# A change to a kernel

A Trainium2 kernel in raw Bass. Each change is traced through the code before it is run; then its result is given, and at the end why.

## The inputs

From the reference program:

~~~python
D_MODEL = 2048
BATCH = 1
SEQ = 1024
DEPTH = 1
CHUNK = 64
Q_BLOCK = 128
N_MIXERS = 4
BRANCH = D_MODEL
EPS = 1e-6
NEG_INF = -1e30
DIFF_V_DIM = 256
DIFF_HEADS = BRANCH // DIFF_V_DIM
DIFF_QK_DIM = DIFF_V_DIM // 2
BAND_HEAD_DIM = 64
BAND_HEADS = BRANCH // BAND_HEAD_DIM
BAND_PAST_CHUNKS = 8
BAND_PAST = BAND_PAST_CHUNKS * CHUNK
BAND_LEN = BAND_PAST + CHUNK
REL_CLIP = 256
FOX_HEAD_DIM = 128
FOX_HEADS = BRANCH // FOX_HEAD_DIM
POOL_WINDOWS = (2, 4, 8, 16)
POOL_GROUP = BRANCH // len(POOL_WINDOWS)
kernel_name = "hybrid_interleaved_streaming_encoder"
_drawn_inputs = setup_inputs
def setup_inputs(seed: int = 0) -> dict:
    key = jax.random.key(seed)
    ks = jax.random.split(key, 24)
    f32 = jnp.float32
    def nrm(k, shape, scale):
        return jax.random.normal(k, shape, f32) * scale
    D, W = D_MODEL, BRANCH
    return {
        "x": nrm(ks[0], (BATCH, SEQ, D), 1.0),
        "c": nrm(ks[1], (BATCH, D), 1.0),
        "ada_w": nrm(ks[2], (DEPTH, D, 3 * D), 0.5 * D ** -0.5),
        "ada_b": nrm(ks[3], (DEPTH, 3 * D), 0.02),
        "norm_pre": 1.0 + nrm(ks[4], (DEPTH, D), 0.05),
        "norm_post": 1.0 + nrm(ks[5], (DEPTH, D), 0.05),
        "diff_w_in": nrm(ks[6], (D, 4 * W), D ** -0.5),
        "diff_w_out": nrm(ks[7], (W, D), W ** -0.5),
        "diff_lambda_q1": nrm(ks[8], (DIFF_QK_DIM,), 0.1),
        "diff_lambda_k1": nrm(ks[9], (DIFF_QK_DIM,), 0.1),
        "diff_lambda_q2": nrm(ks[10], (DIFF_QK_DIM,), 0.1),
        "diff_lambda_k2": nrm(ks[11], (DIFF_QK_DIM,), 0.1),
        "diff_subln": 1.0 + nrm(ks[12], (DIFF_V_DIM,), 0.05),
        "band_w_in": nrm(ks[13], (D, 4 * W), D ** -0.5),
        "band_w_out": nrm(ks[14], (W, D), W ** -0.5),
        "band_rel_bias": nrm(ks[15], (BAND_HEADS, 2 * REL_CLIP + 1), 0.5),
        "fox_w_in": nrm(ks[16], (D, 4 * W + FOX_HEADS), D ** -0.5),
        "fox_w_out": nrm(ks[17], (W, D), W ** -0.5),
        "fox_forget_bias": 2.0 + nrm(ks[18], (FOX_HEADS,), 0.5),
        "pool_w_in": nrm(ks[19], (D, 2 * W), D ** -0.5),
        "pool_w_out": nrm(ks[20], (W, D), W ** -0.5),
        "pool_group_w": nrm(ks[21], (len(POOL_WINDOWS), POOL_GROUP, POOL_GROUP), POOL_GROUP ** -0.5),
        "pool_scale": 1.0 + nrm(ks[22], (W,), 0.1),
    }
def setup_inputs(seed=0):
    import zlib
    import numpy as np
    out = dict(_drawn_inputs(seed))
    spreads = {}
    factors = {'norm_pre': 3.249,
     'norm_post': 3.669,
     'diff_lambda_q1': 6.293,
     'diff_lambda_k1': 8.0,
     'diff_lambda_q2': 6.444,
     'diff_lambda_k2': 5.28,
     'diff_subln': 4.149}
    for name, (base, spread) in spreads.items():
        noise = np.random.default_rng([zlib.crc32(name.encode()), seed]).standard_normal(out[name].shape)
        drawn = base * np.exp(spread * noise) if base else spread * noise
        out[name] = __import__('jax').numpy.asarray(drawn.astype(out[name].dtype))
    for name, factor in factors.items():
        out[name] = (out[name] * factor).astype(out[name].dtype)
    return out
~~~

## The kernel

This version passes the check below. Parts that the changes do not touch are left out, as marked.

~~~python
from contextlib import ExitStack
import concourse.bass as bass
from concourse import mybir
F32 = mybir.dt.float32
F32R = mybir.dt.float32r
ALU = mybir.AluOpType
ACT = mybir.ActivationFunctionType
AX = mybir.AxisListType
P = 128
EPS = 1e-6
LAMBDA_INIT = 0.8 - 0.6
MASKED = -1e30
CHUNK = 64
def build(nc, x, c, ada_w, ada_b, norm_pre, norm_post, w_in, w_out, lq1, lk1, lq2, lk2, subln, out):
    _, SEQ, D = x.shape
    VD = subln.shape[0]
    HEADS = D // VD
    KT = D // P
    TT = SEQ // P
    HALF = SEQ // 2
    HT = HALF // P
    UK = 4
    UNITS = KT // UK
    COLS = 8
    FIRST = 3
    QKSCALE = float(lq1.shape[0]) ** -0.5
    TG = D // P
    AC = 512
    SUBS = 4
    SR = TG // SUBS
    MCH = 2 * D // AC
    GCH = D // AC
    NB = SEQ // P
    AHEAD = 4
    OT = 2 * KT
    OUT = [(o, j) for j in range(UNITS - 1) for o in range(4)] + [(o, UNITS - 1) for o in range(4)]
    OUT += [(o, j) for o in range(4, OT) for j in range(UNITS)]
# ... lines 38 to 43 stand in the diff
    with ctx:
        def sem(name):
            return ctx.enter_context(nc.semaphore(name))
        base = [nc.sbuf_base]
        def at(name, shape, dt, where=None):
            size = 4
            for n in shape[1:]:
                size *= n
# ... lines 52 to 58 left out
        hT_hi = at("hT_hi", [P, KT, SEQ], F32R)
        hT_lo = at("hT_lo", [P, KT, SEQ], F32R)
        x_tok = at("x_tok", [P, KT, TT, P], F32, hT_hi_at)
        ident = at("ident", [P, P], F32)
        mhalf = at("mhalf", [P, TT], F32)
        w0_raw = at("w0_raw", [P, 2, 2, FIRST * P], F32, [base[0]])
        w_raw = at("w_raw", [P, 4, UK, P], F32)
        w_hi = at("w_hi", [P, 2, UK, P], F32R)
        w_lo = at("w_lo", [P, 2, UK, P], F32R)
        e_at = [base[0]]
        ev = at("ev", [P, 2, 2, HALF], F32R)
        evf = at("evf", [P, 2, HALF], F32)
        gpb = at("gpb", [P, D], F32, e_at)
        yT = at("yT", [P, 2, HALF], F32, e_at)
# ... lines 73 to 75 left out
        yrs = at("yrs", [P, HT], F32)
# ... lines 77 to 80 left out
        cols = at("cols", [P, P], F32)
# ... lines 82 to 86 left out
        mod = at("mod", [P, 3 * KT], F32)
        gpT = at("gpT", [P, P], F32)
# ... lines 89 to 126 left out
        x_sb = at("x_sb", [P, HT, D], F32, e_at)
        hT_lo_at = [hT_hi_at[0]]
        yx = at("yx", [P, KT, SEQ], F32, hT_lo_at)
        x_late = at("x_late", [P, KT, SEQ], F32, [hT_base])
        for used in (s_at, a_at, e_at):
            assert used[0] <= nc.sbuf_usable_end, (used[0], nc.sbuf_usable_end)
        ps = ctx.enter_context(nc.psum_tensor("ps", [P, 8, HALF], F32))
        SC, VX, OB = 4, 6, 7
# ... lines 135 to 140 left out
        oz_dr = dram("oz_dr", [2, KT, P, SEQ])
# ... lines 142 to 152 left out
        acc_ok, acc_used, mod_mm, mod_ok = sem("acc_ok"), sem("acc_used"), sem("mod_mm"), sem("mod_ok")
# ... lines 154 to 156 left out
        gp_ok, gp_mm, gp_cp, gp_st = sem("gp_ok"), sem("gp_mm"), sem("gp_cp"), sem("gp_st")
        w_hi_ok, w_split, w_used = sem("w_hi_ok"), sem("w_split"), sem("w_used")
        proj_done, ev_hi_ok, ev_done = sem("proj_done"), sem("ev_hi_ok"), sem("ev_done")
        oz7_ok, y_moved = sem("oz7_ok"), sem("y_moved")
# ... lines 161 to 168 left out
        oT_done, ozf_ok, oz_hi_ok, oz_ok, oz_st = (sem("oT_done"), sem("ozf_ok"), sem("oz_hi_ok"),
                                                   sem("oz_ok"), sem("oz_st"))
        oz_ld = [sem(f"oz_ld{i}") for i in range(2 * UNITS)]
        gpb_in, xh_in = sem("gpb_in"), sem("xh_in")
        out_done, yT_ok, yx_done, y_ok, yss_ok = (sem("out_done"), sem("yT_ok"), sem("yx_done"),
                                                  sem("y_ok"), sem("yss_ok"))
        yms_ok, yr1, yrs_ok, fin, out_st = sem("yms_ok"), sem("yr1"), sem("yrs_ok"), sem("fin"), sem("out_st")
# ... lines 176 to 179 left out
        R_B, R_PRE, R_POST, R_SUB, R_LAM = 0, 3 * KT, 4 * KT, 5 * KT, 5 * KT + 2
# ... lines 181 to 183 left out
        USED0 = (HEADS * COLS - FIRST) * (UNITS - 1)
# ... lines 185 to 190 left out
        def _(sp):
# ... lines 192 to 218 left out
            def store(h, cc, half):
                G, part, m = h * COLS + cc, cc // 2, cc % 2
                tok = slice(half * HALF, (half + 1) * HALF)
                if part == 2:
# ... lines 223 to 225 left out
                    for s in range(2):
                        last = sp.dma_start(dst[:, :, s, m * P:(m + 1) * P], src[:, :, s])
                        last.then_inc(stored[half], 16)
# ... lines 229 to 238 left out
            def load_qk(h, qb):
                a = h * NB + qb
                if qb == 0:
                    for half in range(2):
                        sp.wait_ge(stored[half], (h * COLS + 4) * 32)
                if not isinstance(a, int) or a > 0:
                    sp.wait_ge(s_done, a * 2)
                tok = slice(qb * P, (qb + 1) * P)
                hd = bass.ds(h * 4, 4)
                sp.dma_start(q_sb[:, :, :].bitcast(F32), q_dr[hd, :, tok].rearrange("s p n -> p s n")).then_inc(q_ld, 16)
                sp.dma_start(k_sb[:, :, tok].bitcast(F32), k_dr[hd, :, tok].rearrange("s p n -> p s n")).then_inc(k_ld, 16)
# ... lines 250 to 265 left out
            def store_oz(h, qb):
                a = h * NB + qb
                sp.wait_ge(oz_ok, a + 1)
                for s in range(2):
                    sp.dma_start(oz_dr[s, bass.ds(h * 2, 2), :, qb * P:(qb + 1) * P].rearrange("m p n -> p m n"),
                                 oz[:, s].bitcast(F32)).then_inc(oz_st, 16)
            def head_steps(h, first):
                for cc in range(COLS):
# ... lines 274 to 285 left out
                    load_qk(*((h - 1, cc + 1) if cc + 1 < NB else (h, 0)))
            for r in range(SUBS):
# ... lines 288 to 291 left out
            for i in range(1, MCH):
                for r in range(SUBS):
                    load_ada(i * SUBS + r)
                    if r == 1:
                        load_w0(i)
            sp.wait_ge(w0_l, MCH)
            for j in range(UNITS):
                load_w(0, FIRST, j)
            g = 0
            for cc in range(FIRST, COLS):
                for j in range(UNITS):
                    if g < GCH * SUBS:
                        load_ada(MCH * SUBS + g)
                        g += 1
                    if cc + 1 < COLS:
                        load_w(0, cc + 1, j)
                    else:
                        load_w(1, 0, j)
                    if j == 1 and cc == FIRST:
                        for c0 in range(FIRST):
                            for half in range(2):
                                store(0, c0, half)
# ... lines 314 to 322 stand in the diff
            LH = HEADS - 1
            def load_wo(u):
                if u < len(OUT):
                    o, j = OUT[u]
                    ct = o % KT
# ... lines 328 to 333 stand in the diff
                        load_w(LH, cc + 1, j)
                    else:
                        load_wo(j)
                nxt(0)
# ... lines 338 to 355 stand in the diff
                for i in range(3):
                    for _ in range(SLOTS[qb][i]):
                        load_wo(u)
# ... lines 359 to 372 stand in the diff
                            sp.wait_ge(gp_st, 16)
                            sp.dma_start(gpb[:, :], gp_dr.rearrange("k p -> (k p)")[None, :].to_broadcast([P, D])).then_inc(gpb_in, 16)
                    if i == 1:
                        if qb == 0:
                            store_oz(LH - 1, NB - 1)
# ... lines 378 to 417 stand in the diff
            nc.gpsimd.memset(ident[:, :], 0.0).then_inc(consts, 1)
            pool.wait_ge(consts, 2)
            nc.gpsimd.affine_select(out=ident[:, :], in_=ident[:, :], compare_op=ALU.not_equal, fill=1.0,
                                    base=0, pattern=[[-1, P]], channel_multiplier=1).then_inc(consts, 1)
            nc.gpsimd.memset(mhalf[:, :], -0.5).then_inc(consts, 1)
            nc.gpsimd.memset(mcol[0:1, :].bitcast(F32), 0.0).then_inc(consts, 1)
            nc.gpsimd.memset(mrow[0:1, :].bitcast(F32), 0.0).then_inc(consts, 1)
# ... lines 425 to 430 left out
            for t in range(TT):
                col = slice(t, t + 1)
                pool.wait_ge(x_sq, t + 1)
                nc.gpsimd.tensor_scalar(rsx[:, col], ssx[:, col], 1.0 / D, EPS, ALU.mult, ALU.add).then_inc(x_ms, 1)
# ... lines 435 to 441 left out
            for k in range(KT):
                for half in range(2):
                    tok = slice(half * HALF, (half + 1) * HALF)
                    pool.wait_ge(h_hi, 2 * k + half + 1)
                    nc.gpsimd.tensor_tensor(hT_lo[:, k, tok], h32[:, k % 2, tok], hT_hi[:, k, tok].bitcast(F32),
# ... lines 447 to 449 left out
            def out_factor(a):
                pool.wait_ge(sq_done, a + 1)
                nc.gpsimd.tensor_tensor(oms[:, :], oss[:, :], inv_vd[:, :], ALU.mult).then_inc(pl_mean, 1)
                pool.wait_ge(pl_mean, a + 1)
                nc.gpsimd.tensor_tensor(oms[:, :], oms[:, :], eps_c[:, :], ALU.add).then_inc(pl_ms, 1)
# ... lines 455 to 459 left out
                nc.gpsimd.tensor_tensor(ofac[:, :], orr[:, :], rinv[:, 0:1], ALU.mult).then_inc(fac_ok, 1)
# ... lines 461 to 463 left out
            for half in range(2):
                pool.wait_ge(yms_ok, half + 1)
                nc.gpsimd.tensor_scalar(yrs[:, :], yms[:, :], 1.0 / D, EPS, ALU.mult, ALU.add).then_inc(yr1, 1)
                pool.wait_ge(yr1, half + 1)
                nc.gpsimd.tensor_tensor(yrs[:, :], yrs[:, :], mhalf[:, 0:HT], ALU.pow).then_inc(yrs_ok, 1)
        @block.scalar
        def _(act):
# ... lines 471 to 478 left out
            for t in range(TT):
                if t == 1:
                    act.wait_ge(lam_mm, 1)
                    A(lam[:, 0:2], ps[:, OB, P:P + 2], ACT.Exp).then_inc(lam_e, 1)
# ... lines 483 to 488 left out
            def h_tile(k):
                act.wait_ge(mod_ok, k // 2 + 1)
                for half in range(2):
                    n = 2 * k + half
                    tok = slice(half * HALF, (half + 1) * HALF)
# ... lines 494 to 496 left out
                    A(h32[:, k % 2, tok], ps[:, VX], ACT.Identity,
                      scale=mod[:, KT + k:KT + k + 1], bias=mod[:, k:k + 1]).then_inc(h_ok, 1)
                    act.wait_ge(h_ok, n + 1)
                    A(hT_hi[:, k, tok], h32[:, k % 2, tok], ACT.Copy).then_inc(h_hi, 1)
# ... lines 501 to 519 left out
            def evict(h, cc):
                G, part = h * COLS + cc, cc // 2
                for half in range(2):
                    if part == 2:
                        continue
                    early = isinstance(h, int) and h == 0 and cc < FIRST
                    if early and cc:
                        act.wait_ge(proj_done, FIRST * 2)
                    elif early:
                        act.wait_ge(proj_done, half + 1)
                    else:
                        act.wait_ge(proj_done, G * 2 + half + 1)
                        act.wait_ge(stored[half], G * 32)
                    src = ps[:, bank_of(h, cc, half)]
                    if part == 3:
                        A(evf[:, half], src, ACT.Tanh, scale=0.5).then_inc(ev_hi_ok, 1)
                    else:
                        dst = ev0[:, cc - 1, half, 0] if early and cc else ev[:, half, 0]
                        A(dst, src, ACT.Copy, scale=QKSCALE if part == 0 else 1.0).then_inc(ev_hi_ok, 1)
            def v_high(h, cc, half):
                act.wait_ge(vt_mm, h * 4 + ((cc % 2) * 2 + half + 1))
                A(ev[:, half, 0], ps[:, VX], ACT.Copy).then_inc(vt_hi, 1)
# ... lines 542 to 547 left out
            def oz_high(h, qb):
                a = h * NB + qb
                act.wait_ge(ozf_ok, a + 1)
                if isinstance(h, int) and h == HEADS - 1:
                    dst = hT_hi[:, KT - 2:KT, qb * P:(qb + 1) * P]
                else:
                    dst = oz[:, 0]
                    act.wait_ge(oz_st, a * 32)
                A(dst, ozf[:, :, :], ACT.Copy).then_inc(oz_hi_ok, 1)
# ... lines 557 to 561 left out
            def square(h, qb):
# ... lines 563 to 567 left out
                A(osq[:, :], ps[:, OB, 0:VD], ACT.Square, scale=rinv[:, 0:1], accum_out=oss[:, :]).then_inc(sq_done, 1)
# ... lines 569 to 587 left out
            for cc in range(FIRST, COLS):
# ... lines 589 to 593 left out
                else:
                    split_w(cc, 1)
                    evict(0, cc - 1)
# ... lines 597 to 605 left out
            with act.Fori(2, HEADS) as h:
                for cc in range(COLS):
                    step(h, cc, True)
            LH = HEADS - 1
            def y_square(o):
# ... lines 611 to 613 left out
                for t in range(HT):
                    if o + t:
                        act.wait_ge(yss_ok, o * HT + t)
                    A(ysq[:, :], ps[:, VX, t * P:(t + 1) * P], ACT.Square,
                      accum_out=yss[:, t, o % KT:o % KT + 1]).then_inc(yss_ok, 1)
            def y_evict(o):
                act.wait_ge(w_used, USED0 + END[o] + 1)
                if o == 0:
                    for half in range(2):
                        act.wait_ge(stored[half], HEADS * COLS * 32)
# ... lines 624 to 630 stand in the diff
                    if n == 1:
                        act.wait_ge(proj_done, HEADS * COLS * 2)
# ... lines 633 to 638 stand in the diff
                    if END[o] == u - 3:
                        y_square(o)
# ... lines 641 to 665 stand in the diff
            def x_scale(t):
                dve.wait_ge(x_rs, t + 1)
                V.tensor_scalar(x_tok[:, :, t, :], x_tok[:, :, t, :], rsx[:, t:t + 1], None, ALU.mult).then_inc(x_sc, 1)
            dve.wait_ge(c_e, 1)
            V.tensor_scalar(cexp[:, :], cexp[:, :], 1.0, None, ALU.add).then_inc(c_ok, 1)
            dve.wait_ge(c_ok, 1)
            V.reciprocal(cexp[:, :], cexp[:, :]).then_inc(c_ok, 1)
            dve.wait_ge(c_ok, 2)
            V.tensor_tensor(cact[:, :], craw[:, :], cexp[:, :], ALU.mult).then_inc(c_ok, 1)
            dve.wait_ge(c_ok, 3)
            def ada_rows(lo, hi):
                for n in range(lo, hi):
                    ch, g = n // TG, n % TG
                    r, t = g // SR, g % SR
                    if t == 0:
                        loads = 2 * min(ch + 1, MCH) + max(ch + 1 - MCH, 0)
# ... lines 682 to 685 left out
                    if g < 2:
                        i = V.tensor_scalar(dst, w, cact[:, g:g + 1], None, ALU.mult)
                    else:
                        dve.wait_ge(acc_ok, n - 1)
                        i = V.scalar_tensor_tensor(dst, w, cact[:, g:g + 1], dst, ALU.mult, ALU.add)
                    i.then_inc(acc_ok, 1)
            def mod_cols(i):
                dve.wait_ge(mod_mm, i + 1)
                k = 2 * i
                V.tensor_tensor(mod[:, k:k + 2], ps[:, OB, 0:2], cols[:, R_B + k:R_B + k + 2], ALU.add).then_inc(mod_sum_ok, 1)
                V.scalar_tensor_tensor(mod[:, KT + k:KT + k + 2], ps[:, OB, 2:4], 1.0,
                                       cols[:, R_B + KT + k:R_B + KT + k + 2], ALU.add, ALU.add).then_inc(mod_sum_ok, 1)
                dve.wait_ge(mod_sum_ok, 2 * i + 2)
                V.tensor_tensor(mod[:, KT + k:KT + k + 2], mod[:, KT + k:KT + k + 2],
                                cols[:, R_PRE + k:R_PRE + k + 2], ALU.mult).then_inc(mod_ok, 1)
            ada_rows(0, SR)
            dve.wait_ge(cols_t, 1)
            V.tensor_copy(cols[:, 0:R_LAM + 4], ps[:, OB, 0:R_LAM + 4]).then_inc(cols_ok, 1)
            dve.wait_ge(cols_ok, 1)
            V.tensor_tensor(lamp[:, 0:1], cols[:, R_LAM:R_LAM + 1], cols[:, R_LAM + 1:R_LAM + 2], ALU.mult).then_inc(lam_p, 1)
            V.tensor_tensor(lamp[:, 1:2], cols[:, R_LAM + 2:R_LAM + 3], cols[:, R_LAM + 3:R_LAM + 4], ALU.mult).then_inc(lam_p, 1)
            V.tensor_scalar(sub8[:, :], cols[:, R_SUB:R_SUB + 2], (1.0 - LAMBDA_INIT) / 2, None, ALU.mult).then_inc(cols_ok, 1)
            ada_rows(SR, TG)
            dve.wait_ge(lam_e, 1)
            V.tensor_tensor(lam[:, 2:3], lam[:, 1:2], lam[:, 0:1], ALU.subtract).then_inc(lam_ok, 1)
            dve.wait_ge(lam_ok, 1)
            V.tensor_scalar(lam[:, 3:4], lam[:, 2:3], -LAMBDA_INIT, None, ALU.add).then_inc(lam_ok, 1)
# ... lines 713 to 721 left out
            def split_w(G, j):
                n = unit_no(G, j)
                dve.wait_ge(w_hi_ok, n + 1)
                V.tensor_tensor(w_lo[:, j % 2], w_raw[:, j], w_hi[:, j % 2].bitcast(F32), ALU.subtract).then_inc(w_split, 1)
            def evict(h, cc):
                G, part = h * COLS + cc, cc // 2
                for half in range(2):
                    src = ps[:, bank_of(h, cc, half)]
                    buf = ev0[:, cc - 1, half] if isinstance(h, int) and h == 0 and 0 < cc < FIRST else ev[:, half]
                    if part == 2:
                        dve.wait_ge(proj_done, G * 2 + half + 1)
                        dve.wait_ge(stored[half], G * 32)
                        V.tensor_copy(evf[:, half], src).then_inc(ev_done, 1)
                        continue
                    n = {0: 0, 1: 4, 3: 8}[part] + (cc % 2) * 2 + half + 1
                    dve.wait_ge(ev_hi_ok, h * 12 + n)
                    if part == 3:
                        V.scalar_tensor_tensor(evf[:, half], evf[:, half], 1.0, src, ALU.add, ALU.mult).then_inc(ev_done, 1)
                    elif part == 0:
                        V.scalar_tensor_tensor(buf[:, 1], src, QKSCALE, buf[:, 0].bitcast(F32),
                                               ALU.mult, ALU.subtract).then_inc(ev_done, 1)
                    else:
                        V.tensor_tensor(buf[:, 1], src, buf[:, 0].bitcast(F32), ALU.subtract).then_inc(ev_done, 1)
            def v_low(h, cc, half):
                dve.wait_ge(vt_hi, h * 4 + ((cc % 2) * 2 + half + 1))
                V.tensor_tensor(ev[:, half, 1], ps[:, VX], ev[:, half, 0].bitcast(F32), ALU.subtract).then_inc(vt_done, 1)
# ... lines 748 to 753 left out
            def out_scale(h, qb):
                a = h * NB + qb
                dve.wait_ge(fac_ok, a + 1)
                if not isinstance(a, int) or a > 0:
                    dve.wait_ge(oT_done, a)
                V.tensor_scalar(o_sb[:, :], ps[:, OB, 0:VD], ofac[:, 0:1], None, ALU.mult).then_inc(o_ok, 1)
            def gate(h, qb):
                a = h * NB + qb
                dve.wait_ge(oT_done, a + 1)
                dve.wait_ge(z_ld, (a + 1) * 16)
                dve.wait_ge(oz_hi_ok, a)
                for m in range(2):
                    i = V.scalar_tensor_tensor(ozf[:, m], ps[:, OB, VD + m * P:VD + (m + 1) * P], sub8[:, m:m + 1],
                                               z_sb[:, m], ALU.mult, ALU.mult)
                i.then_inc(ozf_ok, 1)
            def oz_low(h, qb):
                a = h * NB + qb
                dve.wait_ge(oz_hi_ok, a + 1)
                if isinstance(h, int) and h == HEADS - 1:
                    kts, tok = slice(KT - 2, KT), slice(qb * P, (qb + 1) * P)
                    V.tensor_tensor(hT_lo[:, kts, tok], ozf[:, :, :], hT_hi[:, kts, tok].bitcast(F32),
                                    ALU.subtract).then_inc(oz7_ok, 1)
                else:
                    V.tensor_tensor(oz[:, 1], ozf[:, :, :], oz[:, 0].bitcast(F32), ALU.subtract).then_inc(oz_ok, 1)
            def combine(h, qb):
                a = h * NB + qb
                n = (qb + 1) * P
                dve.wait_ge(exp_done, a * 2 + 2)
                V.reciprocal(rinv[:, :], lsum[:, :]).then_inc(rinv_ok, 1)
                dve.wait_ge(rinv_ok, a + 1)
                V.scalar_tensor_tensor(coef[:, :], lsum[:, 0:1], lam[:, 3:4], rinv[:, 1:2], ALU.mult, ALU.mult).then_inc(coef_ok, 1)
                dve.wait_ge(coef_ok, a + 1)
                V.scalar_tensor_tensor(prob[:, 0, 0:n], prob[:, 1, 0:n], coef[:, 0:1], prob[:, 0, 0:n],
                                       ALU.mult, ALU.add).then_inc(comb_done, 1)
# ... lines 788 to 792 left out
            def step(h, cc, prev):
                G = h * COLS + cc
                ph, pc = (h, cc - 1) if cc else (h - 1, COLS - 1)
                last = (h - 1, cc - 1) if cc else (h - 2, NB - 1)
# ... lines 797 to 807 left out
                combine(h - 1, cc)
                if prev:
                    oz_low(*last)
# ... lines 811 to 816 left out
            it = 0
            for cc in range(FIRST, COLS):
                for j in range(1, UNITS + 1):
                    if cc == FIRST and j == 1:
                        evict(0, 0)
                    split_w(cc + j // UNITS, j % UNITS)
                    if j == 1:
                        if cc == FIRST:
                            for c0 in range(1, FIRST):
                                evict(0, c0)
                        else:
                            evict(0, cc - 1)
                    if (cc - 1) // 2 == 2 and j in (2, 3):
                        v_low(0, cc - 1, j - 2)
                    if it < GCH * SUBS:
                        ada_rows((MCH * SUBS + it) * SR, (MCH * SUBS + it + 1) * SR)
                    if it % SUBS == 0 and it:
                        i = it // SUBS - 1
                        dve.wait_ge(mod_mm, MCH + i + 1)
# ... lines 836 to 846 stand in the diff
                for cc in range(COLS):
                    step(h, cc, True)
            LH = HEADS - 1
            def y_scale(o):
                if o == 0:
                    dve.wait_ge(gpb_in, 16)
                ct = o % KT
                dve.wait_ge(yx_done, o + 1)
                if o < EARLY:
                    dst = yx[:, ct, HALF:SEQ].rearrange("p (t c) -> p t c", c=P)
                elif o < KT:
                    dst = y_sb[:, :, ct * P:(ct + 1) * P]
                else:
                    dst = yx[:, ct, 0:HALF].rearrange("p (t c) -> p t c", c=P)
                V.tensor_tensor(dst, ps[:, VX].rearrange("p (t c) -> p t c", c=P),
                                gpb[:, ct * P:(ct + 1) * P].rearrange("p (o c) -> p o c", o=1).to_broadcast([P, HT, P]),
                                ALU.mult).then_inc(y_ok, 1)
            def y_rms(half):
                dve.wait_ge(yss_ok, (half + 1) * KT * HT)
                V.tensor_reduce(out=yms[:, :], in_=yss[:, :, :], axis=AX.X, op=ALU.add).then_inc(yms_ok, 1)
            def finish(half, t):
                if t == 0:
                    dve.wait_ge(yrs_ok, half + 1)
                    dve.wait_ge(xh_in, (half + 1) * HT * 16)
# ... lines 871 to 885 stand in the diff
                if u == END[KT - 1] + 4:
                    y_rms(0)
                if 0 <= u - END[KT - 1] - 5 < HT:
                    finish(0, u - END[KT - 1] - 5)
            u = 0
# ... lines 891 to 915 stand in the diff
            dve.wait_ge(y_ok, EARLY)
# ... lines 917 to 923 stand in the diff
        @block.tensor
        def _(pe):
            MM, TR = nc.tensor.matmul, nc.tensor.transpose
            pe.wait_ge(consts, 8)
            pe.wait_ge(rows_in, 8 * 16)
            TR(ps[:, OB, 0:R_LAM + 4], rows[0:R_LAM + 4, :], ident[0:R_LAM + 4, 0:R_LAM + 4]).then_inc(cols_t, 1)
            pe.wait_ge(lam_p, 2)
            MM(ps[:, OB, P:P + 2], ones[:, :], lamp[:, :], start=True, stop=True).then_inc(lam_mm, 1)
            def mod_sum(ch):
                pe.wait_ge(acc_ok, (ch + 1) * TG)
                if ch:
                    pe.wait_ge(mod_ok, ch)
                else:
                    pe.wait_ge(lam_e, 1)
                for b in range(4):
                    dst, bc = ps[:, OB, b:b + 1], slice(b * P, (b + 1) * P)
# ... lines 940 to 942 left out
            def x_tiles(k, half):
# ... lines 944 to 946 left out
                if k == 0:
                    pe.wait_ge(x_sc, (half + 1) * HT)
                for t in range(HT):
                    i = TR(ps[:, VX, t * P:(t + 1) * P], x_tok[:, k, half * HT + t], ident[:, :])
# ... lines 951 to 958 left out
            for k in range(KT):
# ... lines 960 to 967 left out
                for n, (half, cc) in enumerate(pairs):
                    tok = slice(half * HALF, (half + 1) * HALF)
                    wc = slice(cc * P, (cc + 1) * P)
                    pe.wait_ge(h_lo, 2 * k + half + 1)
                    last = three(ps[:, bank_of(0, cc, half)], w0_hi[:, i % 2, k % 2, wc], w0_lo[:, i % 2, k % 2, wc],
                                 hT_hi[:, k, tok], hT_lo[:, k, tok], k == 0, k == KT - 1)
                    if k == KT - 1:
                        last.then_inc(proj_done, 1)
                    elif n in (1, 4):
                        x_tiles(k + 1, n // 4)
                if k % 2 and i < MCH - 1:
                    last.then_inc(w0_used, 1)
            def unit(h, cc, j):
# ... lines 981 to 983 left out
                for half in range(2):
                    tok = slice(half * HALF, (half + 1) * HALF)
                    bank = bank_of(h, cc, half)
                    for kk in range(UK):
                        k = j * UK + kk
                        last = three(ps[:, bank], w_hi[:, j % 2, kk], w_lo[:, j % 2, kk], hT_hi[:, k, tok], hT_lo[:, k, tok],
                                     k == 0, k == KT - 1)
                    if j == UNITS - 1:
                        last.then_inc(proj_done, 1)
                if j < UNITS - 1:
                    last.then_inc(w_used, 1)
# ... lines 995 to 1003 left out
            def scores(h, qb, m):
# ... lines 1005 to 1013 left out
                for b in range(0, n, HALF):
# ... lines 1015 to 1017 left out
                    last = three(dst, q_sb[:, 2 * m], q_sb[:, 2 * m + 1], k_sb[:, 2 * m, b:e], k_sb[:, 2 * m + 1, b:e], True, not own)
                    if own:
                        last = MM(ps[:, SC + b // HALF, e - b - P:e - b], mcol[0:1, :], mrow[0:1, :], start=False, stop=True)
                last.then_inc(s_done, 1)
            def turn(h, qb):
                a = h * NB + qb
                pe.wait_ge(comb_done, a + 1)
                for b in range(qb + 1):
                    last = TR(ps[:, SC + b // HT, (b % HT) * P:(b % HT + 1) * P], prob[:, 0, b * P:(b + 1) * P], ident[:, :])
                last.then_inc(t_done, 1)
            def weighted(h, qb):
# ... lines 1029 to 1032 left out
                for b in range(qb + 1):
                    last = three(ps[:, OB, 0:VD], aT_hi[:, b], aT_lo[:, b], v_sb[:, b, 0], v_sb[:, b, 1], b == 0, b == qb)
                last.then_inc(pv_done, 1)
            def o_turn(h, qb):
                a = h * NB + qb
                pe.wait_ge(o_ok, a + 1)
                for m in range(2):
                    last = TR(ps[:, OB, VD + m * P:VD + (m + 1) * P], o_sb[:, m * P:(m + 1) * P], ident[:, :])
                last.then_inc(oT_done, 1)
# ... lines 1042 to 1058 left out
                weighted(h - 1, cc)
            g = 0
            for cc in range(FIRST, COLS):
                pe.wait_ge(ev_done, 2 if cc == FIRST else 2 * (cc - 1))
                for j in range(UNITS):
                    unit(0, cc, j)
                    if (cc - 1) // 2 == 2 and j in (0, 1):
                        v_turn(0, cc - 1, j)
# ... lines 1067 to 1074 stand in the diff
            with pe.Fori(2, HEADS) as h:
                for cc in range(COLS):
                    step(h, cc, True)
            LH = HEADS - 1
            def y_turn(o):
                pe.wait_ge(yT_ok, o + 1)
                if o:
                    pe.wait_ge(yss_ok, o * HT)
                else:
                    pe.wait_ge(vt_done, HEADS * 4)
                for t in range(HT):
                    i = TR(ps[:, VX, t * P:(t + 1) * P], yT[:, o % 2, t * P:(t + 1) * P], ident[:, :])
                i.then_inc(yx_done, 1)
            def tick(u):
                if u < len(OUT):
                    o, j = OUT[u]
                    half = o // KT
                    tok = slice(half * HALF, (half + 1) * HALF)
                    if j == 0:
                        if o < 4:
                            pe.wait_ge(ev_done, HEADS * COLS * 2 - (2 if o < 2 else 3 - o))
                        else:
                            pe.wait_ge(yT_ok, o - 3)
                    if o == half * KT:
                        pe.wait_ge(oz_ld[half * UNITS + j], 2 * 16)
                        if j == UNITS - 1:
                            pe.wait_ge(oz7_ok, (half + 1) * HT)
                    pe.wait_ge(w_split, U0 + u + 1)
                    for kk in range(UK):
                        k = j * UK + kk
                        last = three(ps[:, o % 4], w_hi[:, u % 2, kk], w_lo[:, u % 2, kk], hT_hi[:, k, tok], hT_lo[:, k, tok],
                                     k == 0, k == KT - 1)
                    last.then_inc(w_used, 1)
                for o in range(OT):
                    if END[o] == u - 2:
                        y_turn(o)
            u = 0
            for qb in range(NB):
                n0, n1, n2 = SLOTS[qb]
# ... lines 1114 to 1146 left out
~~~

## The check

Each version is built for the chip and then run in the instruction-level simulator with its race detector on. The run must end, and the outputs must be finite and agree with the reference within bounds. A version can fail by a data race, a semaphore race, a deadlock, NaN or inf, wrong values, a read of memory that it has not written, or a refusal by the build. The simulator fills memory that was never written with NaN and refuses most reads of bytes that still belong to an earlier tile.

## Change 1, to the kernel above

~~~diff
--- before.py
+++ after.py
@@ -38,6 +38,7 @@
     END = {o: u for u, (o, j) in enumerate(OUT) if j == UNITS - 1}
     SLOTS = [(1, 1, 1), (1, 1, 1), (1, 1, 1), (1, 1, 0), (1, 2, 2), (2, 2, 2), (2, 2, 2), (2, 2, 2)]
     assert sum(SLOTS[qb][i] for qb in range(4) for i in range(3)) < 12
+    PARTS = 2
     EARLY = 8
     assert END[EARLY] + 3 > sum(map(sum, SLOTS)) > END[EARLY - 1]
     ctx = ExitStack()
@@ -314,9 +315,9 @@
                     if j == 2 and cc > FIRST:
                         for half in range(2):
                             store(0, cc - 1, half)
+            load_qk(0, 0)
             sp.wait_ge(gp_cp, 1)
             sp.dma_start(gp_dr[:, :], gpT[0:KT, :]).then_inc(gp_st, 16)
-            load_qk(0, 0)
             head_steps(1, True)
             with sp.Fori(2, HEADS - 1) as h:
                 head_steps(h, False)
@@ -328,6 +329,20 @@
                     sp.wait_ge(w_split, U0 + u - 3)
                     sp.dma_start(w_raw[:, u % 4],
                                  w_out_v[:, j * UK:(j + 1) * UK, ct * P:(ct + 1) * P]).then_inc(w_in_s[u % 4], 16)
+            def load_oz(half, s, j):
+                tok = slice(half * HALF, (half + 1) * HALF)
+                kts = slice(j * UK, min((j + 1) * UK, KT - 2))
+                sp.dma_start((hT_hi, hT_lo)[s][:, kts, tok].bitcast(F32),
+                             oz_dr[s, kts, :, tok].rearrange("k p n -> p k n")).then_inc(oz_ld[half * UNITS + j], 16)
+            def load_oz_first(j):
+                if j < UNITS - 1:
+                    sp.wait_ge(w_used, USED0 - (UNITS - 2) + j)
+                else:
+                    sp.wait_ge(proj_done, HEADS * COLS * 2)
+                if j == 0:
+                    sp.wait_ge(oz_st, ((LH - 1) * NB + HT) * 32)
+                load_oz(0, 0, j)
+                load_oz(0, 1, j)
             for cc in range(COLS):
                 def nxt(j):
                     if cc + 1 < COLS:
@@ -338,18 +353,15 @@
                 load_v(LH - 1, cc)
                 nxt(1)
                 nxt(2)
+                if cc == COLS - 1:
+                    load_oz_first(0)
                 store_oz(*((LH - 1, cc - 1) if cc else (LH - 2, NB - 1)))
                 for half in range(2):
                     store(*((LH, cc - 1) if cc else (LH - 1, COLS - 1)), half)
                 nxt(3)
                 load_z(LH - 1, cc)
                 load_qk(*((LH - 1, cc + 1) if cc + 1 < NB else (LH, 0)))
-            def load_oz(half, j):
-                tok = slice(half * HALF, (half + 1) * HALF)
-                kts = slice(j * UK, min((j + 1) * UK, KT - 2))
-                for s, t in enumerate((hT_hi, hT_lo)):
-                    sp.dma_start(t[:, kts, tok].bitcast(F32),
-                                 oz_dr[s, kts, :, tok].rearrange("k p n -> p k n")).then_inc(oz_ld[half * UNITS + j], 16)
+            load_oz_first(1)
             u = 4
             for qb in range(NB):
                 load_v(LH, qb)
@@ -359,14 +371,13 @@
                         u += 1
                     if i == 0:
                         if qb == 0:
-                            sp.wait_ge(proj_done, HEADS * COLS * 2)
-                            sp.wait_ge(oz_st, ((LH - 1) * NB + HT) * 32)
-                            load_oz(0, 0)
                             for half in range(2):
                                 store(LH, COLS - 1, half)
-                            load_oz(0, 1)
                         if qb in (1, 2):
-                            load_oz(0, qb + 1)
+                            load_oz_first(qb + 1)
+                        if qb >= NB - UNITS:
+                            sp.wait_ge(oz_st, LH * NB * 32)
+                            load_oz(1, 0, qb - NB + UNITS)
                         if qb == 3:
                             for half in range(2):
                                 sp.wait_ge(stored[half], HEADS * COLS * 32)
@@ -378,40 +389,47 @@
                         load_z(LH, qb)
                         if qb + 1 < NB:
                             load_qk(LH, qb + 1)
-            def load_x(half):
-                for t in range(HT):
-                    r = (half * HT + t) * P
-                    if half:
-                        sp.dma_start(x_late[:, :, t * P:(t + 1) * P],
-                                     x[0, r:r + P, :].rearrange("p (k c) -> p k c", c=P)).then_inc(xh_in, 16)
-                    else:
-                        sp.dma_start(x_sb[:, t], x[0, r:r + P, :]).then_inc(xh_in, 16)
-            def store_out(half):
-                for t in range(HT):
-                    sp.wait_ge(fin, half * HT + t + 1)
-                    r = (half * HT + t) * P
-                    if half:
-                        sp.dma_start(out[0, r:r + P, :].rearrange("p (k c) -> p k c", c=P),
-                                     x_late[:, :, t * P:(t + 1) * P]).then_inc(out_st, 16)
-                    else:
-                        sp.dma_start(out[0, r:r + P, :], x_sb[:, t]).then_inc(out_st, 16)
+            def load_x(half, t):
+                r = (half * HT + t) * P
+                if half:
+                    sp.dma_start(x_late[:, :, t * P:(t + 1) * P],
+                                 x[0, r:r + P, :].rearrange("p (k c) -> p k c", c=P)).then_inc(xh_in, 16)
+                else:
+                    sp.dma_start(x_sb[:, t], x[0, r:r + P, :]).then_inc(xh_in, 16)
+            def store_out(half, t):
+                r = (half * HT + t) * P
+                if half:
+                    for e in range(PARTS):
+                        sp.wait_ge(fin, HT + t * PARTS + e + 1)
+                        kts = slice(e * KT // PARTS, (e + 1) * KT // PARTS)
+                        sp.dma_start(out[0, r:r + P, kts.start * P:kts.stop * P].rearrange("p (k c) -> p k c", c=P),
+                                     x_late[:, kts, t * P:(t + 1) * P]).then_inc(out_st, 16)
+                else:
+                    sp.wait_ge(fin, t + 1)
+                    sp.dma_start(out[0, r:r + P, :], x_sb[:, t]).then_inc(out_st, 16)
             moved = u - 4
             for u in range(moved, len(OUT) + 3):
                 load_wo(u + 4)
-                if u == moved + 2:
-                    sp.wait_ge(y_moved, 1)
-                    sp.wait_ge(oz7_ok, NB)
-                    sp.wait_ge(oz_st, LH * NB * 32)
-                    load_x(0)
-                if moved + 3 <= u < moved + 3 + UNITS:
-                    load_oz(1, u - moved - 3)
-                if u == END[KT - 1] + 3:
-                    sp.wait_ge(w_used, USED0 + END[KT - 1] + 1)
-                    load_x(1)
-                if u == END[KT - 1] + 9:
-                    store_out(0)
-            store_out(1)
-            sp.wait_ge(out_st, 2 * HT * 16)
+                e = (u - moved - 3) // 2
+                if (u - moved - 3) % 2 == 0 and 0 <= e < UNITS + HT:
+                    if e == 0:
+                        sp.wait_ge(y_moved, 1)
+                        sp.wait_ge(oz7_ok, NB)
+                    if e < UNITS:
+                        load_oz(1, 1, e)
+                    else:
+                        load_x(0, e - UNITS)
+                e = (u - END[KT - 1] - 3) // 2
+                if (u - END[KT - 1] - 3) % 2 == 0 and 0 <= e < 2 * HT:
+                    if e == 0:
+                        sp.wait_ge(w_used, USED0 + END[KT - 1] + 1)
+                    if e < HT:
+                        load_x(1, e)
+                    else:
+                        store_out(0, e - HT)
+            for t in range(HT):
+                store_out(1, t)
+            sp.wait_ge(out_st, (HT + HT * PARTS) * 16)
         @block.gpsimd
         def _(pool):
             nc.gpsimd.memset(ones[:, :], 1.0).then_inc(consts, 1)
@@ -624,7 +642,7 @@
                 if o >= 2:
                     act.wait_ge(yx_done, o - 1)
                 A(yT[:, o % 2], ps[:, o % 4], ACT.Copy).then_inc(yT_ok, 1)
-            def tick(u):
+            def split_next(u):
                 n = u + 1
                 if n < len(OUT):
                     act.wait_ge(w_in_s[n % 4], (HEADS * COLS - FIRST + n // 4 + 1) * 16)
@@ -633,6 +651,7 @@
                     else:
                         act.wait_ge(w_used, USED0 + n - 1)
                     A(w_hi[:, n % 2], w_raw[:, n % 4], ACT.Copy).then_inc(w_hi_ok, 1)
+            def tiles_done(u):
                 for o in range(OT):
                     if END[o] == u - 1:
                         y_evict(o)
@@ -641,25 +660,36 @@
             u = 0
             for qb in range(NB):
                 n0, n1, n2 = SLOTS[qb]
+                split_next(u)
                 exps(LH, qb, 0)
-                for i in range(n0):
-                    tick(u + i)
-                    if i == 0 and qb == 0:
-                        evict(LH, COLS - 1)
+                tiles_done(u)
+                if qb == 0:
+                    evict(LH, COLS - 1)
+                for i in range(1, n0):
+                    split_next(u + i)
+                    tiles_done(u + i)
+                split_next(u + n0)
                 exps(LH, qb, 1)
-                for i in range(n1):
-                    tick(u + n0 + i)
-                    if i == 0:
-                        oz_high(*((LH, qb - 1) if qb else (LH - 1, NB - 1)))
+                oz_high(*((LH, qb - 1) if qb else (LH - 1, NB - 1)))
+                tiles_done(u + n0)
+                for i in range(1, n1):
+                    split_next(u + n0 + i)
+                    tiles_done(u + n0 + i)
+                if n2:
+                    split_next(u + n0 + n1)
                 aT_high(LH, qb)
                 for i in range(n2):
-                    tick(u + n0 + n1 + i)
+                    if i:
+                        split_next(u + n0 + n1 + i)
+                    tiles_done(u + n0 + n1 + i)
                 square(LH, qb)
                 u += n0 + n1 + n2
-            tick(u)
+            split_next(u)
+            tiles_done(u)
             oz_high(LH, NB - 1)
             for v in range(u + 1, len(OUT) + 3):
-                tick(v)
+                split_next(v)
+                tiles_done(v)
         @block.vector
         def _(dve):
             V = nc.vector
@@ -836,11 +866,14 @@
                         k = 4 * i
                         V.tensor_tensor(mod[:, 2 * KT + k:2 * KT + k + 4], ps[:, OB, 0:4],
                                         cols[:, R_B + 2 * KT + k:R_B + 2 * KT + k + 4], ALU.add).then_inc(mod_ok, 1)
+                        if i == GCH - 1:
+                            dve.wait_ge(mod_ok, MCH + GCH)
+                            V.tensor_tensor(mod[:, 2 * KT:3 * KT], mod[:, 2 * KT:3 * KT], cols[:, R_POST:R_POST + KT],
+                                            ALU.mult).then_inc(gp_ok, 1)
+                    if it == GCH * SUBS + 2:
+                        dve.wait_ge(gp_mm, 1)
+                        V.tensor_copy(gpT[0:KT, :], ps[0:KT, OB, 0:P]).then_inc(gp_cp, 1)
                     it += 1
-            dve.wait_ge(mod_ok, MCH + GCH)
-            V.tensor_tensor(mod[:, 2 * KT:3 * KT], mod[:, 2 * KT:3 * KT], cols[:, R_POST:R_POST + KT], ALU.mult).then_inc(gp_ok, 1)
-            dve.wait_ge(gp_mm, 1)
-            V.tensor_copy(gpT[0:KT, :], ps[0:KT, OB, 0:P]).then_inc(gp_cp, 1)
             for cc in range(COLS):
                 step(1, cc, cc > 0)
             with dve.Fori(2, HEADS) as h:
@@ -871,15 +904,19 @@
                     dve.wait_ge(y_ok, (half + 1) * KT)
                 if half:
                     tok = slice(t * P, (t + 1) * P)
-                    y, r = yx[:, :, tok], x_late[:, :, tok]
+                    for e in range(PARTS):
+                        kts = slice(e * KT // PARTS, (e + 1) * KT // PARTS)
+                        y, r = yx[:, kts, tok], x_late[:, kts, tok]
+                        V.scalar_tensor_tensor(r, y, yrs[:, t:t + 1], r, ALU.mult, ALU.add).then_inc(fin, 1)
                 else:
                     y, r = y_sb[:, t], x_sb[:, t]
-                V.scalar_tensor_tensor(r, y, yrs[:, t:t + 1], r, ALU.mult, ALU.add).then_inc(fin, 1)
-            def tick(u):
+                    V.scalar_tensor_tensor(r, y, yrs[:, t:t + 1], r, ALU.mult, ALU.add).then_inc(fin, 1)
+            def split_next(u):
                 n = u + 1
                 if n < len(OUT):
                     dve.wait_ge(w_hi_ok, U0 + n + 1)
                     V.tensor_tensor(w_lo[:, n % 2], w_raw[:, n % 4], w_hi[:, n % 2].bitcast(F32), ALU.subtract).then_inc(w_split, 1)
+            def tiles_done(u):
                 for o in range(OT):
                     if END[o] == u - 3:
                         y_scale(o)
@@ -891,25 +928,34 @@
             for qb in range(NB):
                 n0, n1, n2 = SLOTS[qb]
                 last = (LH, qb - 1) if qb else (LH - 1, NB - 1)
+                split_next(u)
                 maxes(LH, qb, 0)
-                for i in range(n0):
-                    tick(u + i)
-                    if i == 0:
-                        out_scale(*last)
-                        if qb == 0:
-                            evict(LH, COLS - 1)
+                out_scale(*last)
+                if qb == 0:
+                    evict(LH, COLS - 1)
+                tiles_done(u)
+                for i in range(1, n0):
+                    split_next(u + i)
+                    tiles_done(u + i)
+                split_next(u + n0)
                 maxes(LH, qb, 1)
-                for i in range(n1):
-                    tick(u + n0 + i)
-                    if i == 0:
-                        gate(*last)
-                        combine(LH, qb)
-                        oz_low(*last)
+                gate(*last)
+                combine(LH, qb)
+                oz_low(*last)
+                tiles_done(u + n0)
+                for i in range(1, n1):
+                    split_next(u + n0 + i)
+                    tiles_done(u + n0 + i)
+                if n2:
+                    split_next(u + n0 + n1)
                 aT_low(LH, qb)
                 for i in range(n2):
-                    tick(u + n0 + n1 + i)
+                    if i:
+                        split_next(u + n0 + n1 + i)
+                    tiles_done(u + n0 + n1 + i)
                 u += n0 + n1 + n2
-            tick(u)
+            split_next(u)
+            tiles_done(u)
             out_scale(LH, NB - 1)
             gate(LH, NB - 1)
             oz_low(LH, NB - 1)
@@ -917,7 +963,8 @@
             V.tensor_copy(y_sb[:, :, 0:EARLY * P].rearrange("p t (k c) -> p k t c", c=P),
                           yx[:, 0:EARLY, HALF:SEQ].rearrange("p k (t c) -> p k t c", c=P)).then_inc(y_moved, 1)
             for v in range(u + 1, len(OUT) + 3):
-                tick(v)
+                split_next(v)
+                tiles_done(v)
             y_rms(1)
             for t in range(HT):
                 finish(1, t)
@@ -1067,8 +1114,9 @@
                     g += 1
                     if g % SUBS == 0 and g <= GCH * SUBS:
                         mod_sum(MCH + g // SUBS - 1)
-            pe.wait_ge(gp_ok, 1)
-            TR(ps[0:KT, OB, 0:P], mod[:, 2 * KT:3 * KT], ident[:, :]).then_inc(gp_mm, 1)
+                    if g == GCH * SUBS + 2:
+                        pe.wait_ge(gp_ok, 1)
+                        TR(ps[0:KT, OB, 0:P], mod[:, 2 * KT:3 * KT], ident[:, :]).then_inc(gp_mm, 1)
             pe.wait_ge(gp_cp, 1)
             for cc in range(COLS):
                 step(1, cc, cc > 0)
~~~

### Trace

1. Hunks in diff order.
- Constant `PARTS = 2`.
- SP: `load_qk(0, 0)` moves above the `gp_cp` wait and the gp_dr store.
- SP: `load_oz` now takes one of hT_hi/hT_lo. `load_oz_first` waits on w_used, proj_done and oz_st. Half 0, j=0 is loaded at cc=7 and j=1 after that loop.
- SP, qb loop: j=2 and 3 at qb 1 and 2; the second half of hT_hi at qb 4..7.
- SP tail: loads and stores spread over u; `store_out(1, t)` in two parts; the final out_st count changes.
- ACT and DVE: `tick` becomes `split_next` and `tiles_done`. Splits move before exps/maxes/aT; out_scale, gate, combine, oz_low, oz_high and DVE's evict move before `tiles_done`.
- DVE: the gp product and gpT copy move into the `it` loop. `finish(1)` gives two fin increments per t.
- PE: the gp transpose (bank OB) moves to g==18.

2. Constants: KT=16, HT=4, UNITS=4, NB=8, HEADS=8, MCH=8, GCH=4, USED0=(64-3)*3=183. OUT has 128 entries. END = 12,13,14,15 for o=0..3, then 4o+3 (END[7]=31, END[15]=63). SLOTS sum to 34, so moved=34. Group starts are 0,1,2 | 3,4,5 | 6,7,8 | 9,10 | 11,12,14 | 16,18,20 | 22,24,26 | 28,30,32.

3. Does `load_oz_first(0)` overwrite hT that PE still reads? The wait is w_used >= 183-2+0 = 181. Units of G=63 give 181, 182, 183 at j=0, 1, 2, each on the last matmul of half 1. The Trainium skill's TensorE page states that MATMULs complete in program order, so 181 means k 0..3 has been read for both halves. j=1 uses 182, j=2 uses 183, and j=3 uses proj_done 128. Rows 14 and 15 are excluded by `min((j + 1) * UK, KT - 2)`. Closed.

4. Is oz_dr written by then? The wait is oz_st >= (48+4)*32, which is a=0..51. SP has already issued up to (6,5), a=53. Could a later store fill the count? Each store needs `oz_ok, a + 1`, and `oz_high` for that a waits `act.wait_ge(oz_st, a * 32)`. Store 52 therefore starts only after all 52 earlier ones have landed. The count is exact.

5. Does SP stall itself at cc=7? `load_wo(2)` just before waits w_split >= U0-1, the split of unit (7,7,2). Its w_hi slot was freed by unit (7,7,0), so 181 has already been reached. `load_wo(3)` likewise implies 182 before `load_oz_first(1)`. No new blocking.

6. Half 1 of hT_hi at qb 4..7: `load_oz(1, 0, 0..3)` writes tokens 512..1023. SP passed proj_done 128 at qb=2, so head 7's projections no longer read them. Output units below 64 read tokens 0..511. Early y tiles sit in `yx`, placed at the address after x_tok, which is hT_lo, so hT_hi is untouched by them. The oz_st wait 56*32 has its last store (6,7) issued at qb 0, i==1. hT_lo half 1 comes at u=37,39,41,43, after `y_moved`. PE needs both DMAs at u=64 with oz_ld >= 32, and each index receives two increments. Closed.

7. Tail: `load_x(0, t)` at u=45,47,49,51, read by finish(0) from u=68. `load_x(1, t)` at 66..72 after w_used USED0+64; x_late's first 512 columns are hT_hi half 0, last read by unit 63. xh_in is shared by both halves. load_x(0,3) is issued at u=51 and load_x(1,0) at 66, about fifteen units later; the order is not proved here. `store_out(0, t)` at 74..80 waits fin t+1, raised at DVE ticks 68..71, so it cannot stall SP in a cycle.

8. fin: half 0 gives 4. Half 1 waits 4+2t+e+1, and DVE increments once per part in the same order, ending at 12. Parts cover kts 0:8 and 8:16, columns 0:1024 and 1024:2048. out_st is (4+8)*16=192 from 4+8 DMAs. Exact.

9. gp move. DVE `it` runs 0..19. At it=16, i=3: wait mod_mm 12, add, mod_ok reaches 12, wait, product, gp_ok. PE reaches mod_sum(11) at g=16, after unit (6,3), needing rows finished at it=15. PE at g=18, after unit (7,1), waits gp_ok. DVE split (7,1) at that same it=16, before the product. DVE at it=18 first splits (7,3), whose slot is freed by unit (7,1), issued before the transpose, then waits gp_mm. No cycle. OB's previous reader, the mod add, precedes gp_ok, and step(1) still waits gp_cp. Closed.

10. `load_qk(0, 0)` no longer follows gp_cp. Could q_sb or k_sb overlap start-up buffers? Their placement is left out. SP last issued `load_w(1, 0, 3)`; by the visible raw-slot pattern that needs the split of (0,7,3), DVE it=18, though load_w's body is also left out. On DVE's strict FIFO this is behind the last ada row (it 15) and behind mod_mm 12. ev0's stores fall under the stored >= 128 wait. gpT and mod have their own addresses. No printed line shows a conflict.

11. Can the early splits deadlock? ACT `split_next(u)` waits w_used USED0+u, that is units up to u-1. At qb=5, u=16, it needs unit 15 from PE's tick 15, whose matmul precedes its y_turn(1). Split 18 before exps(5,1) needs unit 17, in the previous group. `split_next(0)` waits proj_done 128, which does not depend on exps(7,0,0). DVE's first split of a block waits only for ACT's same split, which follows square(qb-1), work of the earlier block. Each n is split once: at qb=3 n2=0 skips the third and qb=4 continues at 11.

12. Are tile steps now too late? PE y_turn(o) runs at END+2 and waits for yss_ok from ACT slot END[o-1]+3. Same-slot pairs exist only at 15, 16 and 17. Slot 15 is second in its group. Slot 16 starts qb=5: DVE does maxes, out_scale (7,4), then tiles_done; out_scale needs fac_ok from square(7,4) and the earlier oT_done, both past. Slot 17 is plain.

13. Middle groups: gate, combine, oz_low and oz_high now precede tiles_done at 12, 18, 24, 30. combine waits exps(.,1), and oz_low waits oz_high; both are ahead of ACT's tiles_done. The y_evict(5) of slot 24 is awaited by PE tick 25. A cycle would need PE's o_turn after tick 25. Those PE lines are left out; the old code ran gate after the first middle tick on DVE, which fits o_turn at or before that point. Not shown as a fault.

14. Memory under the reorder: w_hi stays protected by w_used, w_lo by w_hi_ok behind it, and w_raw by `w_split, U0 + u - 3`. Output banks are kept by `yT_ok, o - 3` and ev_done 126..128. No access loses its wait.

15. Weighing: the riskiest new access is the hT load during the last projection, closed by w_used 181..183 and proj_done 128. Remaining risk lies in the unseen position of o_turn (a hang) and the unseen placement of q_sb (a race). The forecast is a pass.

Verdict before the run: it passes the check (chance of passing: 83 in 100).

### Result

The version passed the check.

## Why change 1 passed

A near version deadlocked:

~~~text
DeadlockException: Deadlock detected!
simulate(): machine quiescent with 17 timeline(s) still parked — deadlock:
  core 0 I-1540: parked on SemWait { wait: SyncWait { sync_type: semaphore, id: 150, ant_name: Some("w_split"), wait_mode: sem_ge_imm, wait_value: Some(259), wait_reg: None }, receive_overhead_ns: 0 }
  core 0 I-1968: parked on SemWait { wait: SyncWait { sync_type: semaphore, id: 176, ant_name: Some("sq_done"), wait_mode: sem_ge_reg, wait_value: None, wait_reg: Some("Pool_tmp_1965") }, receive_overhead_ns: 35 }
[cut]
~~~

From that version to this one:

~~~diff
--- before.py
+++ after.py
@@ -671,6 +671,6 @@
                 split_next(u + n0)
                 exps(LH, qb, 1)
+                oz_high(*((LH, qb - 1) if qb else (LH - 1, NB - 1)))
                 tiles_done(u + n0)
-                oz_high(*((LH, qb - 1) if qb else (LH - 1, NB - 1)))
                 for i in range(1, n1):
                     split_next(u + n0 + i)
@@ -941,11 +941,10 @@
                 maxes(LH, qb, 1)
                 gate(*last)
-                if n1 > 1:
-                    tiles_done(u + n0)
-                    split_next(u + n0 + 1)
                 combine(LH, qb)
                 oz_low(*last)
-                tiles_done(u + n0 + (n1 > 1))
-                assert n1 <= 2
+                tiles_done(u + n0)
+                for i in range(1, n1):
+                    split_next(u + n0 + i)
+                    tiles_done(u + n0 + i)
                 if n2:
                     split_next(u + n0 + n1)
~~~

The tightest place is slot 12 at qb=4 (slots 11 | 12, 13 | 14, 15). OUT[12] is (0, 3), so PE's unit 12 waits `pe.wait_ge(oz7_ok, (half + 1) * HT)`, that is 4. The fourth increment comes from `oz_low(7, 3)`, which DVE runs in this same block.

The near version puts `split_next(u + n0 + 1)`, the split of unit 14, before `combine` and `oz_low`. DVE then waits for ACT's high half. ACT waits `w_used, USED0 + n - 1` = 183 + 13, which unit 12 must supply. Unit 12 waits for `oz_low`, behind DVE's split: a cycle.

The parked `w_split` 259 is likely SP's `load_wo(18)`: `U0 + u - 3` with U0 = 244, counted from 61 × 4 units because its line is left out. That wait needs unit 14's split. Pool's `sq_done` wait fits an ACT that never reaches `square`. The message names no cycle.

Here `oz_low(*last)` precedes the loop holding that split. The splits ahead of it, of units 12 and 13, need only units through 10 and 11, all with j < 3. The rule comes from the code: on an in-order engine, no wait may depend on work queued behind it. By the printed lines, moving `oz_high` on ACT is not needed to break this cycle.

The trace in hindsight. The forecast was right. Step 11 came nearest, with "Split 18 before exps(5,1) needs unit 17", the correct `w_used` arithmetic. It tested qb=5 and the entry to the phase, not qb=4, and never followed unit 12 to `oz7_ok` 4. Step 13 had `oz_low` ahead of `tiles_done` but did not ask which PE unit needs it, so the tightest dependency went unclosed. Steps 10 and 13 rested on left-out lines (placement of `q_sb`, position of `o_turn`). The run meets no fault at either, nor at the shared `xh_in` count of step 7. That count's order stays unproved for a chip, where it was not run.

To carry over. When weight splits are moved ahead of other work on an in-order engine, follow each split's `w_used` wait to the matmul unit that satisfies it. Then check that every semaphore this unit waits on, here `oz7_ok`, is raised by work queued before the split.
